# A change to a kernel

A Trainium2 kernel in Tile for eight cores. Each change is traced through the code before it is run; then its result is given, and at the end why.

## The inputs

From the reference program:

~~~python
D_MODEL = 1024
BATCH = 1
SEQ = 512
DEPTH = 1
DEC_BATCH = 1
DEC_SEQ = 1024
PAST_LEN = 128
GRID_W = 64
HEAD_DIM = 64
RMS_EPS = 1e-6
NEG_INF = -1e30
NA_HEADS = 8
NA_WIN_ROWS = 8
NA_WIN_COLS = 16
NA_COL_BLOCK = 16
NA_KEY_COLS = NA_COL_BLOCK + NA_WIN_COLS
DIFF_HEADS = 4
DIFF_Q_BLOCK = 128
DIL_PAIRS = ((128, 1), (512, 4), (2048, 16))
DIL_GROUPS = 3
DIL_HEADS = 4
DIL_Q_BLOCK = 64
A_W = NA_HEADS * HEAD_DIM
B_QK = DIFF_HEADS * 2 * HEAD_DIM
B_W = DIFF_HEADS * 2 * HEAD_DIM
C_QKV = DIL_GROUPS * DIL_HEADS * HEAD_DIM
C_W = DIL_HEADS * HEAD_DIM
N_BRANCH = 3
IN_SPLITS = (A_W, A_W, A_W, A_W, B_QK, B_QK, B_W, B_W, C_QKV, C_QKV, C_QKV, C_W, N_BRANCH * D_MODEL)
IN_WIDTH = 4 * A_W + 2 * B_QK + 2 * B_W + 3 * C_QKV + C_W + N_BRANCH * D_MODEL
kernel_name = 'hybrid_natten_diff_dilated_encoder'
_drawn_inputs = setup_float32
def setup_float32(seed: int = 0) -> dict:
    key = jax.random.key(0)
    ks = jax.random.split(key, 13)
    f32 = jnp.float32
    nrm = lambda k_, shape: jax.random.normal(k_, shape, dtype=f32)
    return {
        'x_prompt': nrm(ks[0], (BATCH, SEQ, D_MODEL)),
        'x_sample': nrm(ks[1], (DEC_BATCH, DEC_SEQ, D_MODEL)),
        'g_norm': 1.0 + 0.05 * nrm(ks[2], (DEPTH, D_MODEL)),
        'w_in': nrm(ks[3], (DEPTH, D_MODEL, IN_WIDTH)) * D_MODEL ** -0.5,
        'b_gate': 0.1 * nrm(ks[4], (DEPTH, N_BRANCH, D_MODEL)),
        'rpb': 0.1 * nrm(ks[5], (DEPTH, NA_HEADS, 2 * NA_WIN_ROWS - 1, 2 * NA_WIN_COLS - 1)),
        'lam_qk': 0.1 * nrm(ks[6], (DEPTH, 4, HEAD_DIM)),
        'g_diff': 1.0 + 0.05 * nrm(ks[7], (DEPTH, 2 * HEAD_DIM)),
        'w_br_a': nrm(ks[8], (DEPTH, A_W, D_MODEL)) * A_W ** -0.5,
        'w_br_b': nrm(ks[9], (DEPTH, B_W, D_MODEL)) * B_W ** -0.5,
        'w_br_c': nrm(ks[10], (DEPTH, C_W, D_MODEL)) * C_W ** -0.5,
        'w_out': nrm(ks[11], (DEPTH, D_MODEL, D_MODEL)) * D_MODEL ** -0.5,
        'g_final': 1.0 + 0.05 * nrm(ks[12], (D_MODEL,)),
    }
def setup_float32(seed=0):
    import zlib
    import numpy as np
    out = dict(_drawn_inputs(seed))
    spreads = {}
    factors = {'b_gate': 5.637, 'rpb': 8.0, 'g_diff': 4.317}
    for name, (base, spread) in spreads.items():
        noise = np.random.default_rng([zlib.crc32(name.encode()), seed]).standard_normal(out[name].shape)
        drawn = base * np.exp(spread * noise) if base else spread * noise
        out[name] = __import__('jax').numpy.asarray(drawn.astype(out[name].dtype))
    for name, factor in factors.items():
        out[name] = (out[name] * factor).astype(out[name].dtype)
    return out
def setup_inputs():
    return {k: jnp.asarray(v).astype(jnp.bfloat16) for k, v in setup_float32(0).items()}
~~~

## The kernel

This version passes the check below. Parts that the changes do not touch are left out, as marked.

~~~python
import numpy as np
import ml_dtypes
import concourse.bass as bass
from concourse import mybir
from concourse.libnrt import PhysicalAddress
from concourse.replica_groups import get_dma_mask_from_physical, logical_to_physical_core_id
BF = mybir.dt.bfloat16
F32 = mybir.dt.float32
F16 = mybir.dt.float16
AF = mybir.ActivationFunctionType
ALU = mybir.AluOpType
AX = mybir.AxisListType
GROUP = [list(range(8))]
NEG = -1e30
LAM_INIT = 0.2
EPS = 1e-6
def input_shard_spec():
    ax = ("core_a", "core_b", "hbm")
    return {"x_prompt": (None, ax, None), "x_sample": (None, ax, None)}
def _slopes(n):
    return 2.0 ** (-8.0 * np.arange(1, n + 1) / n)
def _table_b():
    out = np.zeros((8, 128, 1792), np.float16)
    a = np.arange(128)[:, None]
    f = np.arange(1792)[None, :]
    for c in range(8):
        out[c] = -_slopes(4)[c // 2] * np.abs(2 * a + (c % 2) - (f - 768))
    return out
# ... lines 29 to 43 left out
A_KINDS = ((0, 0, 8, 16), (0, 12, 0, 16), (8, 12, 4, 16))
A_NK = (256, 384, 384)
A_OFF = (0, 256, 640)
# ... lines 47 to 51 left out
        k0 = 4 if kind == 2 else 0
        nr = A_NK[kind] // 32
        for ci, (cb, ks) in enumerate(((0, 0), (1, 8), (3, 32))):
# ... lines 55 to 65 left out
def _sel_a():
    out = np.zeros((128, 8, 128), np.float32)
    for cb, ks in enumerate((0, 8, 24, 32)):
        for b2 in range(2):
            for rr in range(2):
                for j in range(32):
                    out[64 * rr + ks + j, cb * 2 + b2, 32 * (2 * b2 + rr) + j] = 1.0
    return out.astype(ml_dtypes.bfloat16)
C_QA, C_K0, C_KA, C_ZA, C_KB, C_QB, C_Q1, C_Q0, C_K1, C_K2, C_ZC, C_Q2, C_ZB, C_VB, C_V0, C_VA, C_V1, C_V2 = (
    0, 64, 128, 192, 256, 384, 512, 576, 640, 704, 768, 832, 896, 1024, 1152, 1216, 1280, 1344)
NW = 1408
def kernel(tc, ins, outs):
    nc = tc.nc
    spool = tc.sbuf_pool(name="const", bufs=1)
    wpool = tc.sbuf_pool(name="work", bufs=2)
    ppool = tc.psum_pool(name="ps", bufs=1)
    dpool = tc.tile_pool(name="dr", bufs=1, space=bass.MemoryType.DRAM)
    with spool as sp, wpool as wp, ppool as pp, dpool as dp:
        _body(tc, nc, ins, outs, sp, wp, pp, dp)
def _body(tc, nc, ins, outs, sp, wp, pp, dp):
    V, S, G, T, Y = nc.vector, nc.scalar, nc.gpsimd, nc.tensor, nc.sync
    load = {"v": 0.0, "s": 0.0}
    def evac(out, in_, n, scale=None, fast=False):
        cv = n * (0.6 if fast else 1.1) + 80
        cs = n * 0.87 + 110
        if load["v"] + cv <= load["s"] + cs:
            load["v"] += cv
            if scale is None:
                return V.tensor_copy(out, in_)
            return V.tensor_scalar_mul(out, in_, scale)
        load["s"] += cs
        if scale is None:
            return S.copy(out, in_)
        return S.activation(out, in_, AF.Copy, scale=scale)
    def mm_ps(shape, name, dt=F32):
        return pp.tile(shape, dt, name=name, tag="mm", bufs=2)
    with tc.block(schedule_with_timeline_sim=True):
        eps = sp.tile([128, 1], F32, name="eps")
        V.memset(eps[:], EPS)
        S.activation(eps[:], eps[:], AF.Square)
        xs = sp.tile([128, 1024], BF, name="xs", tag="xs")
        xp = sp.tile([64, 1024], BF, name="xp", tag="xp")
        Y.dma_start(out=xs[:], in_=ins["x_sample"][0])
        Y.dma_start(out=xp[:], in_=ins["x_prompt"][0])
        gn = sp.tile([128, 8], BF, name="gn")
        S.dma_start(out=gn[:], in_=ins["g_norm"][0].rearrange("(k p) -> p k", p=128))
        ident = sp.tile([128, 128], BF, name="ident")
        idt = nc.inline_tensor(np.eye(128, dtype=ml_dtypes.bfloat16), "idt")
        S.dma_start(out=ident[:], in_=idt[:, :])
        lq = sp.tile([128, 4, 64], BF, name="lq")
        S.dma_start(out=lq[:], in_=ins["lam_qk"][0:1].rearrange("o a b -> o (a b)").to_broadcast([128, 256]).rearrange("p (a b) -> p a b", a=4))
        gd = sp.tile([128, 1], BF, name="gd")
        S.dma_start(out=gd[:], in_=ins["g_diff"][0].rearrange("(p o) -> p o", o=1))
        bg = sp.tile([24, 128], BF, name="bg")
        S.dma_start(out=bg[:], in_=ins["b_gate"][0].rearrange("b (k p) -> (b k) p", p=128))
# ... lines 121 to 125 left out
        w1 = sp.tile([128, 8, 1024], BF, name="w1", tag="big3")
        w2 = sp.tile([128, 8, NW - 1024], BF, name="w2", tag="w2")
        def wc(k, col, n):
            return w1[:, k, col:col + n] if col < 1024 else w2[:, k, col - 1024:col - 1024 + n]
        def ldw(col, off, n, reg, mul):
            Y.dma_start(out=wc(slice(None), col, n), in_=win[:, :, bass.ds(reg * mul + off, n)])
        oc = lambda base, g: base + g * 256
        tabB = sp.tile([128, 1792], F16, name="tabB")
# ... lines 134 to 136 left out
        tabC = sp.tile([128, 1152], F32, name="tabC")
        tcc_ = nc.inline_tensor(_table_c(), "tabC_c")
        bias = sp.tile([128, 3, 1024], BF, name="biasA")
        selA = sp.tile([128, 8, 128], BF, name="selA", tag="selA")
        gfb = sp.tile([128, 1024], BF, name="gfb")
        mhalf = sp.tile([128, 1], F32, name="mhalf")
        V.memset(mhalf[:], -0.5)
        giS = sp.tile([128, 8, 128], BF, name="giS", tag="mTs")
        giP = sp.tile([128, 8, 64], BF, name="giP", tag="mTp")
        hS = sp.tile([128, 8, 1024], BF, name="hS", tag="big1")
        hP = sp.tile([128, 8, 512], BF, name="hP", tag="big2")
        id2 = sp.tile([128, 128], BF, name="id2")
        V.tensor_scalar_mul(id2[:], ident[:], 2.0)
        gnf = sp.tile([128, 8], F32, name="gnf")
        V.tensor_copy(gnf[:], gn[:])
        for (xt, n, gi) in ((xs, 128, giS), (xp, 64, giP)):
            ss = wp.tile([128, 1], F32, name="ss0")
            jk = wp.tile([128, 1024], BF, name="jk")
            if n == 64:
                S.activation(jk[0:n, :], xt[:], AF.Square, scale=1.0 / 32, accum_out=ss[0:n, :])
                V.tensor_scalar_add(ss[0:n, :], ss[0:n, :], EPS)
            else:
                V.tensor_tensor_reduce(out=jk[0:n, :], in0=xt[:], in1=xt[:], op0=ALU.mult, op1=ALU.add, scale=1.0 / 1024, scalar=EPS, accum_out=ss[0:n, :])
            rs = wp.tile([128, 1], F32, name="rs0")
            G.tensor_tensor(rs[0:n, :], ss[0:n, :], mhalf[0:n, :], op=ALU.pow)
            dg = wp.tile([128, 128], BF, name="dg")
            V.tensor_scalar_mul(dg[0:n, 0:n], ident[0:n, 0:n], rs[0:n, :])
            for kh in range(2):
                pt = pp.tile([128, 4, n], F32, name="pt0", tag="T", bufs=2)
                for k in range(4):
                    T.matmul(pt[:, k, :], xt[:, (4 * kh + k) * 128:(4 * kh + k + 1) * 128], dg[0:n, 0:n], start=True, stop=True)
                if kh == 0 or n == 64:
                    V.tensor_tensor(gi[:, 4 * kh:4 * kh + 4, :], pt[:], gnf[:, 4 * kh:4 * kh + 4].unsqueeze(2).to_broadcast([128, 4, n]), op=ALU.mult)
                else:
                    for k in range(4):
                        S.activation(gi[:, 4 + k, :], pt[:, k, :], AF.Copy, scale=gnf[:, 4 + k:5 + k])
        with tc.collective(replica_groups=GROUP, shared_outs=[hS[:], hP[:]], sems=3) as cc:
            for sem, ht, gi, ks in ((cc.sems[0], hS, giS, slice(0, 4)), (cc.sems[1], hS, giS, slice(4, 8)), (cc.sems[2], hP, giP, slice(0, 8))):
                inc = cc.remote_dma_broadcast_einops(ht[:, ks, :], gi[:, ks, :], remote_sem=sem, repeat="R p k t -> S p k (R t)")
                cc.wait_inc(sem, inc, acquire=[ht[:, ks, :]])
        warm = pp.tile([128, 512], F32, name="warm", tag="O", bufs=1)
        for _ in range(8):
            T.matmul(warm[:], giS[:, 0, :], giS[:, 0:4, :], start=True, stop=True)
        xrs = sp.tile([128, 1024], BF, name="xrs", tag="xs")
        xrp = sp.tile([128, 512], BF, name="xrp", tag="xp")
        for t in (selA[0:1, 0, 0:1], bias[0:1, 0, 0:1], gfb[0:1, 0:1], xrs[0:1, 0:1], xrs[64:65, 0:1], xrp[0:1, 0:1], xrp[32:33, 0:1], xrp[64:65, 0:1], xrp[96:97, 0:1]):
            G.tensor_copy(t, hS[0:1, 7, 0:1])
        V.tensor_copy(tabC[0:1, 0:1], hS[0:1, 0, 0:1])
        V.tensor_copy(tabB[0:1, 0:1], hS[0:1, 0, 0:1])
# ... lines 186 to 207 left out
        def tables_c():
            Y.dma_start(out=selA[:], in_=sA[:, :, :])
            Y.dma_start(out=bias[:], in_=mk[:, :, :])
        def tables():
            for r in range(8):
                G.dma_start(out=ub[r * 16:(r + 1) * 16, :, :], in_=band[:, :, 7 - r:23 - r, :].rearrange("p c a b -> p c (a b)"))
            for kind in range(3):
                n = A_NK[kind]
                o = 0 if kind == 2 else 128
                bv = bias[:, :, A_OFF[kind]:A_OFF[kind] + n]
                G.tensor_tensor(bv, bv, ub[:, :, o:o + n], op=ALU.add)
        ub = sp.tile([128, 3, 512], BF, name="ub", tag="recvs")
        sA = nc.inline_tensor(_sel_a(), "selA_c")
        band = sp.tile([16, 3, 23, 32], BF, name="band", tag="tg")
        def band_build():
            z = wp.tile([1, 640], BF, name="z640", bufs=1)
            V.memset(z[:], 0.0)
            rpd = dp.tile([1, 640], BF, name="rpd")
            S.dma_start(out=rpd[:], in_=z[:])
            flip = wp.tile([16, 16], BF, name="flip", bufs=1)
# ... lines 228 to 231 left out
            br = wp.tile([16, 15, 48], BF, name="br", bufs=1)
            S.dma_start(out=br[:], in_=bass.AP(tensor=rpd[:].tensor, offset=rpd[:].offset + 64 - 16, ap=[[1, 16], [31, 15], [1, 48]]))
            V.memset(band[:], 0.0)
            for lo, hi in ((0, 10), (10, 15)):
                pf = mm_ps([128, 480], "pfl")
                n = (hi - lo) * 48
                T.matmul(pf[0:16, 0:n], flip[:], br[:, lo:hi, :].rearrange("p a b -> p (a b)"), start=True, stop=True)
                pv = pf[0:16, 0:n].rearrange("p (a b) -> p a b", b=48)
                for ci in range(3):
                    V.tensor_copy(band[:, ci, 4 + lo:4 + hi, :], pv[:, :, 16 - 8 * ci:48 - 8 * ci])
        lprod = sp.tile([128, 2, 64], F32, name="lprod")
        lsum = sp.tile([128, 2], F32, name="lsum")
        V.tensor_tensor(lprod[:], lq[:, 0:4:2, :], lq[:, 1:4:2, :], op=ALU.mult)
        V.tensor_reduce(lsum[:], lprod[:], axis=AX.X, op=ALU.add)
        lexp = sp.tile([128, 2], F32, name="lexp")
        S.activation(lexp[:], lsum[:], AF.Exp)
        nlam = sp.tile([128, 1], F32, name="nlam")
        V.tensor_tensor(nlam[:], lexp[:, 1:2], lexp[:, 0:1], op=ALU.subtract)
        V.tensor_scalar_add(nlam[:], nlam[:], -LAM_INIT)
        gdf = sp.tile([128, 1], F32, name="gdf")
        V.tensor_scalar_mul(gdf[:], gd[:], 0.5 * (1.0 - LAM_INIT))
        bgf = sp.tile([128, 24], F32, name="bgf")
        pbg = pp.tile([128, 24], BF, name="pbg", tag="T", bufs=2)
        T.transpose(pbg[:], bg[:], ident[0:24, 0:24])
        V.tensor_scalar_mul(bgf[:], pbg[:], 0.5)
        sqk = sp.tile([128, 1], F32, name="sqk")
        V.memset(sqk[0:64, :], 0.125)
        V.memset(sqk[64:128, :], 1.0)
        class Seq:
            pass
        seqs = []
        for nm in ("s", "p"):
            q = Seq()
            q.nm = nm
            q.L = 1024 if nm == "s" else 512
            q.h = hS if nm == "s" else hP
            q.per = q.L // 8
            q.own = q.L // 2
# ... lines 270 to 272 left out
        def h_all(q, k, t0, n):
            return q.h[:, k, t0:t0 + n]
        def h_own(q, k, a0, n):
            return q.h[:].rearrange("p k (a two) -> p k a two", two=2)[:, k, a0:a0 + n, bass.ds(par, 1)]
        def silu(out, ps, n, p0, p1):
            th = wp.tile([128, 512], F32, name="th")
            S.activation(th[p0:p1, 0:n], ps, AF.Tanh, scale=0.5)
            V.scalar_tensor_tensor(out, th[p0:p1, 0:n], 1.0, ps, op0=ALU.add, op1=ALU.mult)
            load["v"] += n * 1.1 + 80
            load["s"] += n * 0.87 + 110
        def project(q):
            nm = q.nm
            L, own = q.L, q.own
            pack = sp.tile([128, 8 * L], BF, name="pack" + nm, tag="pack" + nm)
            pad = sp.tile([128, 4 * own], BF, name="pad" + nm)
            at = [0]
            def take(n):
                at[0] += n
                return pack[:, at[0] - n:at[0]]
            q.qak0, q.kb, q.zz = take(L), take(L), take(L)
            q.k12 = take(own)
            lo0 = at[0]
            q.qb1, q.q2p, q.q0p = take(own), take(own), take(own)
            q.zb = take(own)
            q.qb0, q.ka, q.q1p = pad[:, 0:own], pad[:, own:3 * own], pad[:, 3 * own:4 * own]
            for z in (pad[64:128, 0:own], pack[0:64, lo0:lo0 + own], pad[64:128, own:4 * own], pack[0:64, lo0 + own:lo0 + 3 * own]):
                G.tensor_copy(z[0:1, 0:1], giS[0:1, 7, 0:1])
                G.memset(z, 0.0)
            q.vb0 = take(2 * L).rearrange("p (b f) -> p b f", f=256)
            q.va = sp.tile([128, L], BF, name="va" + nm)[:].rearrange("p (g c f) -> p g c f", c=4, f=64)
            def t_all(col, fn):
                for t0 in range(0, q.L, 512):
                    ps = mm_ps([128, 512], "pj")
                    for k in range(8):
                        T.matmul(ps[:], wc(k, col, 128), h_all(q, k, t0, 512), start=(k == 0), stop=(k == 7))
                    fn(ps, t0, 512)
            def t_own(col, fn):
                n = q.own
                ps = mm_ps([128, 512], "pj")
                for k in range(8):
                    T.matmul(ps[:, 0:n], wc(k, col, 128), h_own(q, k, 0, n), start=(k == 0), stop=(k == 7))
                fn(ps, 0, n)
            def f_kaza(ps, t0, n):
                evac(q.ka[0:64, t0:t0 + n], ps[0:64, 0:n], n)
                silu(q.zz[64:128, t0:t0 + n], ps[64:128, 0:n], n, 64, 128)
            def f_zcq2(ps, t0, n):
                silu(q.zz[0:64, 0:n], ps[0:64, 0:n], n, 0, 64)
                evac(q.q2p[64:128, 0:n], ps[64:128, 0:n], n, 0.125)
            def f_qb(ps, t0, n):
                evac(q.qb0[0:64, 0:n], ps[0:64, 0:n], n, 0.125)
                evac(q.qb1[64:128, 0:n], ps[64:128, 0:n], n, 0.125)
            def f_q10(ps, t0, n):
                evac(q.q1p[0:64, 0:n], ps[0:64, 0:n], n, 0.125)
                evac(q.q0p[64:128, 0:n], ps[64:128, 0:n], n, 0.125)
            nb1 = q.own // 256
            q.nb1 = nb1
            q.v1 = sp.tile([128, 2 * nb1, 64], BF, name="v1" + nm)
            nu = q.own // 128
            q.nu = nu
            q.v2 = sp.tile([128, nu, 64], BF, name="v2" + nm)
            def proj_c12():
                t_own(C_K1, lambda ps, t0, n: evac(q.k12[:], ps[:, 0:n], n))
                t_own(C_ZC, f_zcq2)
                t_own(C_Q1, f_q10)
                vt = wp.tile([128, 512], BF, name="vt", tag="hn", bufs=2)
                t_own(C_V1, lambda ps, t0, n: evac(vt[:, 0:n], ps[:, 0:n], n))
                pt = pp.tile([128, 2 * nb1 + nu, 128], BF, name="ptv", tag="T", bufs=2)
                for c in range(2):
                    for b in range(nb1):
                        T.transpose(pt[:, c * nb1 + b, :], vt[:, 0:q.own].rearrange("p (m two) -> p m two", two=2)[:, b * 128:(b + 1) * 128, c], ident[:])
                for u in range(nu):
                    T.transpose(pt[:, 2 * nb1 + u, :], vt[:, 0:q.own].rearrange("p (n u) -> p n u", u=nu)[:, :, u], ident[:])
                evac(q.v1[:], pt[:, 0:2 * nb1, 0:64], 128 * nb1, fast=True)
                evac(q.v2[:], pt[:, 2 * nb1:, 64:128], 64 * nu, fast=True)
            def proj_qak0():
                t_all(C_QA, lambda ps, t0, n: evac(q.qak0[:].rearrange("p (b r c) -> p r b c", b=4, c=16)[:, t0 // 64:t0 // 64 + 8],
                                                   ps[:].rearrange("p (r b c) -> p r b c", b=4, c=16), n, sqk[:]))
            def proj_v():
                for b in range(q.L // 128):
                    ps = mm_ps([128, 256], "pv")
                    for k in range(8):
                        T.matmul(ps[:], h_all(q, k, b * 128, 128), wc(k, C_VB, 256), start=(k == 0), stop=(k == 7))
                    evac(q.vb0[:, b, :], ps[:], 256)
            def proj_qb():
                t_own(C_QB, f_qb)
                t_all(C_KB, lambda ps, t0, n: evac(q.kb[:, t0:t0 + n], ps[:, 0:n], n))
            def proj_zb():
                t_own(C_ZB, lambda ps, t0, n: silu(q.zb[:], ps[:, 0:n], n, 0, 128))
            def proj_a():
                t_all(C_KA, f_kaza)
                ng = q.rows // 4
                for cb in range(4):
                    ps = mm_ps([128, ng, 64], "pv")
                    for b2 in range(2):
                        T.matmul(ps[:], selA[:, cb * 2 + b2, :], q.vb0[:, b2::2, 192:256], start=(b2 == 0), stop=(b2 == 1))
                    evac(q.va[:, :, cb, :], ps[:], 64 * ng)
            q.proj_c12, q.proj_qak0, q.proj_v, q.proj_qb, q.proj_zb, q.proj_a = proj_c12, proj_qak0, proj_v, proj_qb, proj_zb, proj_a
        def softmax(ps, n, tab, m_out, l_out):
            s = wp.tile([128, 1024], F32, name="s", bufs=3)
            V.tensor_tensor_reduce(out=s[:, 0:n], in0=ps, in1=tab, op0=ALU.add, op1=ALU.max, scale=1.0, scalar=-3e38, accum_out=m_out)
            load["v"] += n * 1.05 + 130
            nmx = wp.tile([128, 1], F32, name="nmx", bufs=4)
            V.tensor_scalar_mul(nmx[:], m_out, -1.0)
            P = wp.tile([128, 1024], BF, name="P", bufs=3)
            S.activation(P[:, 0:n], s[:, 0:n], AF.Exp, bias=nmx[:], accum_out=l_out)
            load["s"] += n * 0.87 + 230
            return P
        def transp(P, n):
            nch = n // 128
            pt = pp.tile([128, 8, 128], BF, name="pt", tag="T", bufs=2)
            for j in range(nch):
                T.transpose(pt[:, j, :], P[:, j * 128:(j + 1) * 128], ident[:])
            PT = wp.tile([128, 8, 128], BF, name="PT", bufs=2)
            evac(PT[:, 0:nch, :], pt[:, 0:nch, :], n, fast=True)
            return PT
        def stages(q):
            q.hw = q.own // 8
            q.stage = sp.tile([128, 8, 3 * q.hw], BF, name="stage" + q.nm)
            q.recv = sp.tile([128, 8, 3 * q.hw], BF, name="recv" + q.nm, tag="recv" + q.nm)
            G.tensor_copy(q.stage[0:1, 0, 2 * q.hw:2 * q.hw + 1], giS[0:1, 7, 0:1])
            G.memset(q.stage[0:64, :, 2 * q.hw:3 * q.hw], 0.0)
        def unit(dst, ql, kr, n, tab, vs):
            ps = pp.tile([128, 512], F32, name="sc", tag="S", bufs=3)
            T.matmul(ps[:, 0:n], ql, kr, start=True, stop=True)
            P = softmax(ps[:, 0:n], n, tab, dst[:, 64:65], dst[:, 65:66])
            PT = transp(P, n)
            o = pp.tile([128, 64], F32, name="o", tag="O", bufs=1)
            for j in range(n // 128):
                T.matmul(o[:], PT[:, j, :], vs[j], start=(j == 0), stop=(j == n // 128 - 1))
            evac(dst[:, 0:64], o[:], 64)
        def attend_c12(q):
            nm = q.nm
            q.og = sp.tile([128, 3, q.nb, 66], F32, name="og" + nm)
            o1 = sp.tile([128, 2 * q.nb1, 66], F32, name="o1" + nm)
            o2 = sp.tile([128, q.nu, 66], F32, name="o2" + nm)
            for c in range(2):
                qv = q.q1p.rearrange("p (m two) -> p m two", two=2)[:, :, c]
                kv = q.k12.rearrange("p (m two) -> p m two", two=2)[:, :, c]
                n = q.own // 2
                for b in range(q.nb1):
                    c0 = 512 + 128 - 128 * b
                    unit(o1[:, c * q.nb1 + b, :], qv[:, b * 128:(b + 1) * 128], kv, n, tabC[:, c0:c0 + n],
                         [q.v1[:, c * q.nb1 + j, :] for j in range(q.nb1)])
            t2 = 896 if nm == "s" else 1024
            for u in range(q.nu):
                uv = lambda t: t.rearrange("p (n u) -> p n u", u=q.nu)[:, :, u]
                unit(o2[:, u, :], uv(q.q2p), uv(q.k12), 128, tabC[:, t2:t2 + 128], [q.v2[:, u, :]])
            d1 = dp.tile([q.own, 66], F32, name="d1" + nm)
            d2 = dp.tile([q.own, 66], F32, name="d2" + nm)
            for c in range(2):
                Y.dma_start(out=d1[:].rearrange("(b p two) f -> two p b f", two=2, p=128)[c], in_=o1[:, c * q.nb1:(c + 1) * q.nb1, :])
            Y.dma_start(out=d2[:].rearrange("(n u) f -> n u f", u=q.nu), in_=o2[:])
            Y.dma_start(out=q.og[:, 1, :, :], in_=d1[:].rearrange("(b p) f -> p b f", p=128))
            Y.dma_start(out=q.og[:, 2, :, :], in_=d2[:].rearrange("(b p) f -> p b f", p=128))
        def attend_c0(q):
            for i in range(q.nb):
                lo, hi = max(0, 256 * i - 128), min(q.L, 256 * i + 384)
                c0 = lo - (256 * i - 128)
                unit(q.og[:, 0, i, :], q.q0p[:, i * 128:(i + 1) * 128], q.qak0.rearrange("p (b r c) -> p r b c", b=4, c=16)[:, lo // 64:hi // 64], hi - lo, tabC[:, c0:c0 + hi - lo],
                     [q.vb0[:, j, 128:192] for j in range(lo // 128, hi // 128)])
        def merge_c(q):
            nm, nb, og = q.nm, q.nb, q.og
            M = wp.tile([128, 4], F32, name="cM")
            V.tensor_reduce(M[:, 0:nb], og[:, :, :, 64].rearrange("p g b -> p b g"), axis=AX.X, op=ALU.max)
            d = wp.tile([128, 3, 4], F32, name="cd")
            for g in range(3):
                V.tensor_tensor(d[:, g, 0:nb], og[:, g, :, 64], M[:, 0:nb], op=ALU.subtract)
            e = wp.tile([128, 3, 4], F32, name="ce")
            S.activation(e[:, :, 0:nb], d[:, :, 0:nb], AF.Exp)
            el = wp.tile([128, 3, 4], F32, name="cel")
            V.tensor_tensor(el[:, :, 0:nb], e[:, :, 0:nb], og[:, :, :, 65], op=ALU.mult)
            den = wp.tile([128, 4], F32, name="cden")
            V.tensor_reduce(den[:, 0:nb], el[:, :, 0:nb].rearrange("p g b -> p b g"), axis=AX.X, op=ALU.add)
            V.reciprocal(den[:, 0:nb], den[:, 0:nb])
            V.tensor_scalar_mul(den[:, 0:nb], den[:, 0:nb], 0.5)
            y = wp.tile([128, 4, 64], F32, name="cy")
            t = wp.tile([128, 4, 64], F32, name="ct")
            yb = sp.tile([128, nb, 128], BF, name="cyb" + nm)
            G.memset(yb[:, :, 64:128], 0.0)
            for g in range(3):
                V.tensor_tensor(e[:, g, 0:nb], e[:, g, 0:nb], den[:, 0:nb], op=ALU.mult)
                V.tensor_tensor((y if g == 0 else t)[:, 0:nb, :], og[:, g, :, 0:64], e[:, g, 0:nb].unsqueeze(2).to_broadcast([128, nb, 64]), op=ALU.mult)
                if g:
                    V.tensor_tensor((y if g == 1 else yb)[:, 0:nb, 0:64], y[:, 0:nb, :], t[:, 0:nb, :], op=ALU.add)
            load["v"] += 2500
            pt = pp.tile([128, 4, 128], BF, name="ptc", tag="T", bufs=2)
            for i in range(nb):
                T.transpose(pt[:, i, :], yb[:, i, :], ident[:])
            V.tensor_tensor(q.stage[0:64, :, q.hw:2 * q.hw], pt[0:64, 0:nb, :].rearrange("p b (s a) -> p (b s) a", a=q.hw),
                            q.zz[0:64, 0:q.own].rearrange("p (s a) -> p s a", a=q.hw), op=ALU.mult)
        yas = [sp.tile([128, 128], BF, name="ya%d" % i) for i in range(2)]
        yat = [0]
        for y in yas:
            G.memset(y[:, 0:64], 0.0)
        def attend_a(q):
            for kind, q0, k0 in (((1, 0, 0), (2, 8, 4)) if q.nm == "s" else ((0, 0, 0),)):
                n = A_NK[kind]
                nr = n // 32
                for cb in range(4):
                    ks = (0, 8, 24, 32)[cb]
                    ci = (0, 1, 1, 2)[cb]
                    ps = pp.tile([128, 512], F32, name="sc", tag="S", bufs=3)
                    ql = q.qak0[:, cb * q.rows * 16 + q0 * 16:cb * q.rows * 16 + q0 * 16 + 128]
                    kr = q.ka.rearrange("p (r c) -> p r c", c=64)[:, k0:k0 + nr, ks:ks + 32]
                    T.matmul(ps[:, 0:n], ql, kr, start=True, stop=True)
                    st = wp.tile([128, 4], F32, name="sta", bufs=4)
                    P = softmax(ps[:, 0:n], n, bias[:, ci, A_OFF[kind]:A_OFF[kind] + n], st[:, 0:1], st[:, 1:2])
                    PT = transp(P, n)
                    V.reciprocal(st[:, 2:3], st[:, 1:2])
                    V.tensor_scalar_mul(st[:, 2:3], st[:, 2:3], 0.5)
                    o = pp.tile([128, 64], F32, name="o", tag="O", bufs=1)
                    for j in range(n // 128):
                        T.matmul(o[:], PT[:, j, :], q.va[:, k0 // 4 + j, cb, :], start=(j == 0), stop=(j == n // 128 - 1))
                    y = yas[yat[0] % 2]
                    yat[0] += 1
                    evac(y[:, 64:128], o[:], 64, st[:, 2:3])
                    pt = pp.tile([128, 128], BF, name="pta", tag="T", bufs=2)
                    T.transpose(pt[:], y[:], ident[:])
                    zin = q.zz[64:128, :].rearrange("p (r c) -> p r c", c=64)[:, q0:q0 + 8, cb * 16:cb * 16 + 16]
                    hw = q.hw
                    if q.nm == "s":
                        dst = q.stage[64:128, q0 // 2:q0 // 2 + 4, hw:3 * hw].rearrange("p s (w c) -> p s w c", c=64)[:, :, :, cb * 16:cb * 16 + 16]
                        V.tensor_tensor(dst, pt[64:128, :].rearrange("p (s w c) -> p s w c", w=2, c=16), zin.rearrange("p (s w) c -> p s w c", w=2), op=ALU.mult)
                    else:
                        dst = q.stage[64:128, :, hw + cb * 16:hw + cb * 16 + 16]
                        V.tensor_tensor(dst, pt[64:128, :].rearrange("p (s c) -> p s c", c=16), zin, op=ALU.mult)
                    load["v"] += 500
        def attend_b(q, before_gate):
            L = q.L
            before_gate()
            for i in range(q.nb):
                st = wp.tile([128, 16], F32, name="stb", bufs=3)
                ss = []
                pss = {}
                for hf in range(L // 512):
                    for m in range(2):
                        ps = pp.tile([128, 512], F32, name="sc", tag="S", bufs=3)
                        pss[m, hf] = ps
                        T.matmul(ps[:], (q.qb0, q.qb1)[m][:, i * 128:(i + 1) * 128], q.kb[:, hf * 512:hf * 512 + 512], start=True, stop=True)
                        if hf == 0:
                            ss.append(wp.tile([128, 1024], F32, name="s", bufs=3))
                        f0 = 768 - 256 * i + hf * 512
                        V.tensor_tensor_reduce(out=ss[m][:, hf * 512:hf * 512 + 512], in0=ps[:], in1=tabB[:, f0:f0 + 512], op0=ALU.add, op1=ALU.max,
                                               scale=1.0, scalar=(-3e38 if hf == 0 else st[:, m:m + 1]), accum_out=st[:, m + 2 * hf:m + 2 * hf + 1])
                        load["v"] += 680
                mo = 2 * (L // 512 - 1)
                V.tensor_scalar_mul(st[:, 4:6], st[:, mo:mo + 2], -1.0)
                Ps = []
                for m in range(2):
                    P = wp.tile([128, 1024], BF, name="P", bufs=3)
                    S.activation(P[:, 0:L], ss[m][:, 0:L], AF.Exp, bias=st[:, 4 + m:5 + m], accum_out=st[:, 6 + m:7 + m])
                    load["s"] += L * 0.87 + 230
                    Ps.append(P)
                V.reciprocal(st[:, 8:10], st[:, 6:8])
                V.scalar_tensor_tensor(st[:, 10:11], st[:, 6:7], nlam[:], st[:, 9:10], op0=ALU.mult, op1=ALU.mult)
                W = wp.tile([128, 1024], BF, name="W", bufs=2)
                V.scalar_tensor_tensor(W[:, 0:L], Ps[1][:, 0:L], st[:, 10:11], Ps[0][:, 0:L], op0=ALU.mult, op1=ALU.add)
                load["v"] += L * 1.1 + 400
                PT = transp(W, L)
                o = pp.tile([128, 128], F32, name="ob", tag="O", bufs=1)
                for j in range(L // 128):
                    T.matmul(o[:], PT[:, j, :], q.vb0[:, j, 0:128], start=(j == 0), stop=(j == L // 128 - 1))
                sq = wp.tile([128, 128], F32, name="sq")
                V.tensor_scalar_mul(st[:, 14:15], st[:, 8:9], 128 ** -0.5)
                S.activation(sq[:], o[:], AF.Square, scale=st[:, 14:15], accum_out=st[:, 11:12])
                V.tensor_scalar_add(st[:, 12:13], st[:, 11:12], EPS)
                G.tensor_tensor(st[:, 12:13], st[:, 12:13], mhalf[:], op=ALU.pow)
                V.tensor_tensor(st[:, 13:14], st[:, 12:13], st[:, 8:9], op=ALU.mult)
                y = wp.tile([128, 128], BF, name="yb")
                evac(y[:], o[:], 128, st[:, 13:14])
                pt = pp.tile([128, 128], BF, name="ptb", tag="T", bufs=2)
                T.transpose(pt[:], y[:], ident[:])
                nd = 128 // q.hw
                V.scalar_tensor_tensor(q.stage[:, i * nd:(i + 1) * nd, 0:q.hw], pt[:].rearrange("p (s a) -> p s a", a=q.hw), gdf[:],
                                       q.zb[:, i * 128:(i + 1) * 128].rearrange("p (s a) -> p s a", a=q.hw), op0=ALU.mult, op1=ALU.mult)
        def exchange(q):
            with tc.collective(replica_groups=GROUP, shared_outs=[q.recv[:]], sems=1) as cc:
                (r,) = cc.sems
                inc = cc.remote_dma_broadcast_einops(q.recv[:], q.stage[:], remote_sem=r, rearrange="R p S f -> S p R f")
                cc.wait_inc(r, inc, acquire=[q.recv[:]])
            hw = q.hw
            q.a2 = sp.tile([128, 4, 2 * hw], BF, name="a2" + q.nm)
            q.c2 = sp.tile([128, 4, hw], BF, name="c2" + q.nm)
            for e in range(2):
                half = slice(64 * e, 64 * e + 64)
                Y.dma_start(out=q.a2[half, :, :], in_=q.recv[64:128, e::2, hw:3 * hw])
                Y.dma_start(out=q.c2[half, :, :], in_=q.recv[0:64, 4 * e:4 * e + 4, hw:2 * hw])
        gall = sp.tile([128, 8, 192], BF, name="gall")
        tg = sp.tile([128, 24, 192], BF, name="tg", tag="tg")
        def gates():
            V.tensor_copy(gall[:, :, 0:128].rearrange("p k (two a) -> p k a two", two=2), giS[:].rearrange("p k (a two) -> p k a two", two=2))
            V.tensor_copy(gall[:, :, 128:192].rearrange("p k (two a) -> p k a two", two=2), giP[:].rearrange("p k (a two) -> p k a two", two=2))
            wgx = sp.tile([128, 4, 8, 256], BF, name="wgx", tag="big1")
            for c in range(24):
                ps = mm_ps([128, 192], "pg")
                if c % 2 == 0:
                    if 6 <= c < 14:
                        wg = wgx[:, c // 2 - 3]
                    else:
                        wg = wp.tile([128, 8, 256], BF, name="wg", bufs=3)
                    if c < 6:
                        G.tensor_copy(wg[0:1, 0, 0:1], qs.kb[0:1, 0:1])
                    Y.dma_start(out=wg[:], in_=win[:, :, 6656 + c * 128:6656 + c * 128 + 256])
                for k in range(8):
                    T.matmul(ps[:], wg[:, k, (c % 2) * 128:(c % 2) * 128 + 128], gall[:, k, :], start=(k == 0), stop=(k == 7))
                S.activation(tg[:, c, :], ps[:], AF.Tanh, bias=bgf[:, c:c + 1], scale=0.5)
        def branches(q, wa, wb):
            hw = q.hw
            n = 2 * hw
            g0 = 0 if q.nm == "s" else 128
            per = 4
            mT = q.mT = sp.tile([128, 8, n], BF, name="mT" + q.nm, tag="mT" + q.nm)
            for grp in range(8 // per):
                pa = pp.tile([128, per, n], F32, name="pa", tag="S", bufs=3)
                pc = pp.tile([128, per, n], F32, name="pc", tag="S", bufs=3)
                pb = pp.tile([128, per, n], F32, name="pb", tag="S", bufs=3)
                for jj in range(per):
                    d = (grp * per + jj) * 128
                    for r in range(4):
                        T.matmul(pa[:, jj, :], wa[:, r, d:d + 128], q.a2[:, r, :].rearrange("p (a two) -> p two a", two=2), start=(r == 0), stop=(r == 3))
                    for r in range(2):
                        T.matmul(pc[:, jj, :], wa[:, 4 + r, d:d + 128], q.c2[:, 2 * r:2 * r + 2, :], start=(r == 0), stop=(r == 1))
                for jj in range(per):
                    d = (grp * per + jj) * 128
                    for h in range(4):
                        T.matmul(pb[:, jj, :], wb[:, h, d:d + 128], q.recv[:, 2 * h:2 * h + 2, 0:hw], start=(h == 0), stop=(h == 3))
                ms = []
                for bi, pz in enumerate((pa, pb, pc)):
                    mt = wp.tile([128, per, n], BF, name="mg%d" % bi)
                    V.scalar_tensor_tensor(mt[:], tg[:, bi * 8 + grp * per:bi * 8 + grp * per + per, g0:g0 + n], 1.0, pz[:], op0=ALU.add, op1=ALU.mult)
                    ms.append(mt)
                V.tensor_tensor(ms[0][:], ms[0][:], ms[1][:], op=ALU.add)
                V.tensor_tensor(mT[:, grp * per:(grp + 1) * per, :], ms[0][:], ms[2][:], op=ALU.add)
        def output(q, wo, gfb, gfp, xrs, xrp):
            n = 2 * q.hw
            mT = q.mT
            ssf = wp.tile([128, 4], F32, name="ssf")
            jk = wp.tile([128, 1024], BF, name="jk")
            xg = wp.tile([128, 512], F32, name="th")
            cs = (slice(0, 512), slice(512, 1024))
            def square(hf, ps):
                S.activation(jk[0:n, cs[hf]], ps, AF.Square, scale=1.0 / 32, accum_out=ssf[0:n, hf:hf + 1])
            def rstd():
                V.scalar_tensor_tensor(ssf[0:n, 2:3], ssf[0:n, 0:1], 4 * EPS, ssf[0:n, 1:2], op0=ALU.add, op1=ALU.add)
                G.tensor_tensor(ssf[0:n, 3:4], ssf[0:n, 2:3], mhalf[0:n, :], op=ALU.pow)
            if q.nm == "s":
                fo = sp.tile([128, 1024], BF, name="fos", tag="selA")
                for hf in range(2):
                    ps = mm_ps([128, 512], "pw")
                    T.matmul(ps[:], id2[:], xrs[:, cs[hf]], start=True, stop=False)
                    for k in range(8):
                        T.matmul(ps[:], mT[:, k, :], wo[:, k, cs[hf]], start=False, stop=(k == 7))
                    square(hf, ps[:])
                    if hf == 0:
                        V.tensor_tensor(xg[:], ps[:], gfb[:, cs[0]], op=ALU.mult)
                rstd()
                S.activation(fo[:, cs[0]], xg[:], AF.Copy, scale=ssf[:, 3:4])
                V.scalar_tensor_tensor(fo[:, cs[1]], ps[:], ssf[:, 3:4], gfb[:, cs[1]], op0=ALU.mult, op1=ALU.mult)
            else:
                fo = sp.tile([128, 512], BF, name="fop", tag="recvs")
                pw = mm_ps([128, 512], "pw")
                pz = [pw[64 * hf:64 * hf + 64, :] for hf in range(2)]
                for hf in range(2):
                    T.matmul(pz[hf], id2[:, 64 * hf:64 * hf + 64], xrp[:], start=True, stop=False)
                for k in range(8):
                    for hf in range(2):
                        T.matmul(pz[hf], mT[:, k, :], wo[:, k, cs[hf]], start=False, stop=(k == 7))
                S.activation(jk[:, cs[0]], pw[:], AF.Square, scale=1.0 / 32, accum_out=ssf[:, 0:1])
                for hf in range(2):
                    V.tensor_copy(ssf[64 * hf:64 * hf + 64, 1:2], ssf[64 - 64 * hf:128 - 64 * hf, 0:1])
                V.scalar_tensor_tensor(ssf[:, 2:3], ssf[:, 0:1], 4 * EPS, ssf[:, 1:2], op0=ALU.add, op1=ALU.add)
                G.tensor_tensor(ssf[:, 3:4], ssf[:, 2:3], mhalf[:], op=ALU.pow)
                V.tensor_tensor(xg[:, 0:256], pw[:, 256:512], gfp[:, 256:512], op=ALU.mult)
                V.scalar_tensor_tensor(fo[:, 0:256], pw[:, 0:256], ssf[:, 3:4], gfp[:, 0:256], op0=ALU.mult, op1=ALU.mult)
                S.activation(fo[:, 256:512], xg[:, 0:256], AF.Copy, scale=ssf[:, 3:4])
            return fo
        def deliver():
            quarters = [slice(256 * c, 256 * c + 256) for c in range(4)]
            evs = sp.tile([128, 8, 1024], BF, name="evs", tag="big1")
            evp = sp.tile([128, 8, 512], BF, name="evp", tag="packp")
            with tc.collective(replica_groups=GROUP, shared_outs=[evs[:], evp[:]], sems=6) as cc:
                for q in (qs, qp):
                    fo = fos if q is qs else output(q, *big[2:])
                    if q is qs:
                        parts = [(lambda r, c=c: evs[:, r, c], fo[:, c], sem) for c, sem in zip(quarters, cc.sems)]
                    else:
                        parts = [(lambda r, h=h: evp[h, r, :], fo[h, :], sem) for h, sem in ((slice(0, 64), cc.sems[4]), (slice(64, 128), cc.sems[5]))]
                    for arm in tc.SwitchCoreId([mybir.EngineType.Pool]):
                        rank = arm.logical % 8
                        phys = [logical_to_physical_core_id(arm.logical - rank + c, arm.node_id_4) for c in range(8)]
                        to = PhysicalAddress.from_phys(phys[0], node_id=arm.node_id_4)
                        masks = [get_dma_mask_from_physical(p, phys[0]) for p in phys]
                        arrive = sum(bin(m).count("1") for m in masks[1:])
                        for ev, src, sem in parts:
                            if rank:
                                cc.remote_dma(ev(rank), src, remote_sem=sem, pid=to.pnc, routing_id=to.rid, dma_engine_mask=masks[rank])
                        if rank == 0:
                            if q is qs:
                                cc.wait_entry_barrier(synchronizes=[])
                            for ev, src, sem in parts:
                                cc.wait_inc(sem, arrive, acquire=[ev(slice(1, 8))])
                    S.copy((evs if q is qs else evp)[:, 0, :], fo[:])
                    with tc.If(pid == 0):
                        if q is qs:
                            out = outs[1][0].rearrange("(r a two) d -> two a r d", r=8, two=2)
                            for c in quarters:
                                for two in range(2):
                                    Y.dma_start(out=out[two][:, :, c], in_=evs[two * 64:(two + 1) * 64, :, c])
                        else:
                            out = outs[0][0].rearrange("(r a two) (hf d) -> hf two a r d", r=8, two=2, hf=2)
                            for hf in range(2):
                                for two in range(2):
                                    o = 64 * hf + two * 32
                                    Y.dma_start(out=out[hf, two], in_=evp[o:o + 32, :, :])
        def big_weights():
            wa = sp.tile([128, 6, 1024], BF, name="wa", tag="big3")
            Y.dma_start(out=wa[:, 0:4, :], in_=ins["w_br_a"][0].rearrange("(k p) c -> p k c", p=128))
            for e in range(2):
                Y.dma_start(out=wa[64 * e:64 * e + 64, 4:6, :], in_=ins["w_br_c"][0, 128 * e:128 * e + 128, :].rearrange("(k p) c -> p k c", p=64))
            wb = sp.tile([128, 4, 1024], BF, name="wb", tag="big2")
            Y.dma_start(out=wb[:], in_=ins["w_br_b"][0].rearrange("(k p) c -> p k c", p=128))
            wo = sp.tile([128, 8, 1024], BF, name="wo", tag="packs")
            V.tensor_copy(wo[0:1, 0, 0:1], tg[0:1, 6, 0:1])
            Y.dma_start(out=wo[:], in_=ins["w_out"][0].rearrange("(k p) c -> p k c", p=128))
            Y.dma_start(out=gfb[:], in_=ins["g_final"].rearrange("(o d) -> o d", o=1).to_broadcast([128, 1024]))
            gfp = sp.tile([128, 512], BF, name="gfp", tag="w2")
            for hf in range(2):
                Y.dma_start(out=gfp[64 * hf:64 * hf + 64, :], in_=ins["g_final"][hf * 512:hf * 512 + 512].rearrange("(o d) -> o d", o=1).to_broadcast([64, 512]))
            src = ins["x_sample"][0].rearrange("(a two) d -> two a d", two=2)
            for two in range(2):
                Y.dma_start(out=xrs[two * 64:two * 64 + 64, :], in_=src[two])
            src = ins["x_prompt"][0].rearrange("(a two) (hf d) -> hf two a d", two=2, hf=2)
            for hf in range(2):
                for two in range(2):
                    Y.dma_start(out=xrp[64 * hf + two * 32:64 * hf + two * 32 + 32, :], in_=src[hf, two])
            return wa, wb, wo, gfb, gfp, xrs, xrp
        qs, qp = seqs
        stages(qs)
        stages(qp)
        project(qs)
        project(qp)
        qs.proj_qb()
        tables_c()
        band_build()
        tables()
        qs.proj_v()
        attend_b(qs, qs.proj_zb)
        qs.proj_c12()
        attend_c12(qs)
        qs.proj_qak0()
        attend_c0(qs)
        qs.proj_a()
        attend_a(qs)
        qp.proj_qb()
        qp.proj_v()
        merge_c(qs)
        exchange(qs)
        qp.proj_c12()
        attend_c12(qp)
        attend_b(qp, qp.proj_zb)
        qp.proj_qak0()
        qp.proj_a()
        attend_a(qp)
        attend_c0(qp)
        merge_c(qp)
        exchange(qp)
        gates()
        big = big_weights()
        branches(qs, *big[0:2])
        fos = output(qs, *big[2:])
        branches(qp, *big[0:2])
    deliver()
~~~

## The check

Each version is built for the chip and then run in the instruction-level simulator with its race detector on. The run must end, and the outputs must be finite and agree with the reference within bounds. A version can fail by a data race, a semaphore race, a deadlock, NaN or inf, wrong values, a read of memory that it has not written, or a refusal by the build. The simulator fills memory that was never written with NaN and refuses most reads of bytes that still belong to an earlier tile. Tile gives a tile its slot at its first write; tiles of one tag take their slots in the order in which the code first writes them, while other ready work may be reordered; a deadlock over slots is found when the kernel is built. The race detector takes semaphore waits and drains, with what follows from them, as order. Queue order serves between TensorE's matmuls and transposes, except in the row-tile case below; on another engine it does not order a compute instruction's write after an earlier compute instruction's read, whatever the distance. It also counts as data races, when nothing orders them, two engines on one PSUM bank and 32-partition quadrant, reads included; two matmuls from different row tiles of one tiling mode into one bank and quadrant; and two Pool instructions in which different Q7 cores both read or both write the same 16 partitions, the cores being counted from each operand's start partition. A wait on an engine's compute instruction covers its earlier compute instructions. Most reads of SBUF or PSUM bytes last written under another tensor's name are refused, padding included.

## Change 1, to the kernel above

~~~diff
--- before.py
+++ after.py
@@ -174,9 +174,9 @@
             for sem, ht, gi, ks in ((cc.sems[0], hS, giS, slice(0, 4)), (cc.sems[1], hS, giS, slice(4, 8)), (cc.sems[2], hP, giP, slice(0, 8))):
                 inc = cc.remote_dma_broadcast_einops(ht[:, ks, :], gi[:, ks, :], remote_sem=sem, repeat="R p k t -> S p k (R t)")
                 cc.wait_inc(sem, inc, acquire=[ht[:, ks, :]])
-        warm = pp.tile([128, 512], F32, name="warm", tag="O", bufs=1)
+        obank = pp.tile([128, 4, 128], F32, name="obank", tag="O", bufs=1)
         for _ in range(8):
-            T.matmul(warm[:], giS[:, 0, :], giS[:, 0:4, :], start=True, stop=True)
+            T.matmul(obank[:].rearrange("p a b -> p (a b)"), giS[:, 0, :], giS[:, 0:4, :], start=True, stop=True)
         xrs = sp.tile([128, 1024], BF, name="xrs", tag="xs")
         xrp = sp.tile([128, 512], BF, name="xrp", tag="xp")
         for t in (selA[0:1, 0, 0:1], bias[0:1, 0, 0:1], gfb[0:1, 0:1], xrs[0:1, 0:1], xrs[64:65, 0:1], xrp[0:1, 0:1], xrp[32:33, 0:1], xrp[64:65, 0:1], xrp[96:97, 0:1]):
@@ -257,6 +257,17 @@
         sqk = sp.tile([128, 1], F32, name="sqk")
         V.memset(sqk[0:64, :], 0.125)
         V.memset(sqk[64:128, :], 1.0)
+        ring = {"o": 0, "t": 0}
+        def o_slot(w):
+            ring["o"] += 1
+            return obank[:, ring["o"] % 4, 0:w]
+        tbank = [pp.tile([128, 8, 128], BF, name="tbank%d" % i, tag="T", bufs=2) for i in range(2)]
+        def t_slot(n):
+            if n > 4:
+                ring["t"] += ring["t"] % 2
+            at = ring["t"] % 4
+            ring["t"] += 2 if n > 4 else 1
+            return tbank[at // 2][:, 4 * (at % 2):4 * (at % 2) + n, :]
         class Seq:
             pass
         seqs = []
@@ -336,7 +347,7 @@
                 t_own(C_Q1, f_q10)
                 vt = wp.tile([128, 512], BF, name="vt", tag="hn", bufs=2)
                 t_own(C_V1, lambda ps, t0, n: evac(vt[:, 0:n], ps[:, 0:n], n))
-                pt = pp.tile([128, 2 * nb1 + nu, 128], BF, name="ptv", tag="T", bufs=2)
+                pt = t_slot(2 * nb1 + nu)
                 for c in range(2):
                     for b in range(nb1):
                         T.transpose(pt[:, c * nb1 + b, :], vt[:, 0:q.own].rearrange("p (m two) -> p m two", two=2)[:, b * 128:(b + 1) * 128, c], ident[:])
@@ -379,7 +390,7 @@
             return P
         def transp(P, n):
             nch = n // 128
-            pt = pp.tile([128, 8, 128], BF, name="pt", tag="T", bufs=2)
+            pt = t_slot(nch)
             for j in range(nch):
                 T.transpose(pt[:, j, :], P[:, j * 128:(j + 1) * 128], ident[:])
             PT = wp.tile([128, 8, 128], BF, name="PT", bufs=2)
@@ -396,10 +407,10 @@
             T.matmul(ps[:, 0:n], ql, kr, start=True, stop=True)
             P = softmax(ps[:, 0:n], n, tab, dst[:, 64:65], dst[:, 65:66])
             PT = transp(P, n)
-            o = pp.tile([128, 64], F32, name="o", tag="O", bufs=1)
+            o = o_slot(64)
             for j in range(n // 128):
-                T.matmul(o[:], PT[:, j, :], vs[j], start=(j == 0), stop=(j == n // 128 - 1))
-            evac(dst[:, 0:64], o[:], 64)
+                T.matmul(o, PT[:, j, :], vs[j], start=(j == 0), stop=(j == n // 128 - 1))
+            evac(dst[:, 0:64], o, 64)
         def attend_c12(q):
             nm = q.nm
             q.og = sp.tile([128, 3, q.nb, 66], F32, name="og" + nm)
@@ -455,7 +466,7 @@
                 if g:
                     V.tensor_tensor((y if g == 1 else yb)[:, 0:nb, 0:64], y[:, 0:nb, :], t[:, 0:nb, :], op=ALU.add)
             load["v"] += 2500
-            pt = pp.tile([128, 4, 128], BF, name="ptc", tag="T", bufs=2)
+            pt = t_slot(4)
             for i in range(nb):
                 T.transpose(pt[:, i, :], yb[:, i, :], ident[:])
             V.tensor_tensor(q.stage[0:64, :, q.hw:2 * q.hw], pt[0:64, 0:nb, :].rearrange("p b (s a) -> p (b s) a", a=q.hw),
@@ -480,22 +491,22 @@
                     PT = transp(P, n)
                     V.reciprocal(st[:, 2:3], st[:, 1:2])
                     V.tensor_scalar_mul(st[:, 2:3], st[:, 2:3], 0.5)
-                    o = pp.tile([128, 64], F32, name="o", tag="O", bufs=1)
+                    o = o_slot(64)
                     for j in range(n // 128):
-                        T.matmul(o[:], PT[:, j, :], q.va[:, k0 // 4 + j, cb, :], start=(j == 0), stop=(j == n // 128 - 1))
+                        T.matmul(o, PT[:, j, :], q.va[:, k0 // 4 + j, cb, :], start=(j == 0), stop=(j == n // 128 - 1))
                     y = yas[yat[0] % 2]
                     yat[0] += 1
-                    evac(y[:, 64:128], o[:], 64, st[:, 2:3])
-                    pt = pp.tile([128, 128], BF, name="pta", tag="T", bufs=2)
-                    T.transpose(pt[:], y[:], ident[:])
+                    evac(y[:, 64:128], o, 64, st[:, 2:3])
+                    pt = t_slot(1)[:, 0, :]
+                    T.transpose(pt, y[:], ident[:])
                     zin = q.zz[64:128, :].rearrange("p (r c) -> p r c", c=64)[:, q0:q0 + 8, cb * 16:cb * 16 + 16]
                     hw = q.hw
                     if q.nm == "s":
                         dst = q.stage[64:128, q0 // 2:q0 // 2 + 4, hw:3 * hw].rearrange("p s (w c) -> p s w c", c=64)[:, :, :, cb * 16:cb * 16 + 16]
-                        V.tensor_tensor(dst, pt[64:128, :].rearrange("p (s w c) -> p s w c", w=2, c=16), zin.rearrange("p (s w) c -> p s w c", w=2), op=ALU.mult)
+                        V.tensor_tensor(dst, pt[64:128].rearrange("p (s w c) -> p s w c", w=2, c=16), zin.rearrange("p (s w) c -> p s w c", w=2), op=ALU.mult)
                     else:
                         dst = q.stage[64:128, :, hw + cb * 16:hw + cb * 16 + 16]
-                        V.tensor_tensor(dst, pt[64:128, :].rearrange("p (s c) -> p s c", c=16), zin, op=ALU.mult)
+                        V.tensor_tensor(dst, pt[64:128].rearrange("p (s c) -> p s c", c=16), zin, op=ALU.mult)
                     load["v"] += 500
         def attend_b(q, before_gate):
             L = q.L
@@ -529,21 +540,21 @@
                 V.scalar_tensor_tensor(W[:, 0:L], Ps[1][:, 0:L], st[:, 10:11], Ps[0][:, 0:L], op0=ALU.mult, op1=ALU.add)
                 load["v"] += L * 1.1 + 400
                 PT = transp(W, L)
-                o = pp.tile([128, 128], F32, name="ob", tag="O", bufs=1)
+                o = o_slot(128)
                 for j in range(L // 128):
-                    T.matmul(o[:], PT[:, j, :], q.vb0[:, j, 0:128], start=(j == 0), stop=(j == L // 128 - 1))
+                    T.matmul(o, PT[:, j, :], q.vb0[:, j, 0:128], start=(j == 0), stop=(j == L // 128 - 1))
                 sq = wp.tile([128, 128], F32, name="sq")
                 V.tensor_scalar_mul(st[:, 14:15], st[:, 8:9], 128 ** -0.5)
-                S.activation(sq[:], o[:], AF.Square, scale=st[:, 14:15], accum_out=st[:, 11:12])
+                S.activation(sq[:], o, AF.Square, scale=st[:, 14:15], accum_out=st[:, 11:12])
                 V.tensor_scalar_add(st[:, 12:13], st[:, 11:12], EPS)
                 G.tensor_tensor(st[:, 12:13], st[:, 12:13], mhalf[:], op=ALU.pow)
                 V.tensor_tensor(st[:, 13:14], st[:, 12:13], st[:, 8:9], op=ALU.mult)
                 y = wp.tile([128, 128], BF, name="yb")
-                evac(y[:], o[:], 128, st[:, 13:14])
-                pt = pp.tile([128, 128], BF, name="ptb", tag="T", bufs=2)
-                T.transpose(pt[:], y[:], ident[:])
+                evac(y[:], o, 128, st[:, 13:14])
+                pt = t_slot(1)[:, 0, :]
+                T.transpose(pt, y[:], ident[:])
                 nd = 128 // q.hw
-                V.scalar_tensor_tensor(q.stage[:, i * nd:(i + 1) * nd, 0:q.hw], pt[:].rearrange("p (s a) -> p s a", a=q.hw), gdf[:],
+                V.scalar_tensor_tensor(q.stage[:, i * nd:(i + 1) * nd, 0:q.hw], pt.rearrange("p (s a) -> p s a", a=q.hw), gdf[:],
                                        q.zb[:, i * 128:(i + 1) * 128].rearrange("p (s a) -> p s a", a=q.hw), op0=ALU.mult, op1=ALU.mult)
         def exchange(q):
             with tc.collective(replica_groups=GROUP, shared_outs=[q.recv[:]], sems=1) as cc:
@@ -728,17 +739,17 @@
         merge_c(qs)
         exchange(qs)
         qp.proj_c12()
-        attend_c12(qp)
-        attend_b(qp, qp.proj_zb)
         qp.proj_qak0()
         qp.proj_a()
+        attend_c12(qp)
         attend_a(qp)
-        attend_c0(qp)
-        merge_c(qp)
-        exchange(qp)
         gates()
         big = big_weights()
         branches(qs, *big[0:2])
         fos = output(qs, *big[2:])
+        attend_b(qp, qp.proj_zb)
+        attend_c0(qp)
+        merge_c(qp)
+        exchange(qp)
         branches(qp, *big[0:2])
     deliver()
~~~

### Trace

1. The hunks in order, without judgement.
 - `warm` becomes `obank` [128, 4, 128] F32, tag "O", bufs=1, 2048 bytes per partition; the eight warm-up matmuls write it through a flattened view.
 - New `ring`, `o_slot` (four 512-byte slots in `obank`), `tbank` (two [128, 8, 128] BF tiles, tag "T") and `t_slot` are added.
 - `proj_c12`, `transp`, `merge_c`, `attend_a` and `attend_b` take transposes from `t_slot`.
 - `unit`, `attend_a` and `attend_b` take the output product from `o_slot`.
 - The driver tail moves `qp.proj_qak0()` and `qp.proj_a()` ahead of `attend_c12(qp)`. It also puts `gates()`, `big_weights()`, `branches(qs)` and `output(qs)` ahead of `attend_b(qp, qp.proj_zb)`, `attend_c0(qp)`, `merge_c(qp)` and `exchange(qp)`.

2. PSUM space. Tags: "mm" 2, "T" 2, "S" 3, "O" 1, which is 8 banks. `obank` is 4 x 128 x 4 = 2048 bytes, and one `tbank` is 8 x 128 x 2 = 2048 bytes. Both fit one bank exactly, so the count stays at 8.

3. `t_slot` by hand. First, `attend_b(qs)` asks for 8: ring 0, `at` = 0, tbank0 columns 0 to 7, ring 2. Then it asks for 1: `at` = 2, tbank1 slot 0, ring 3. The next trip asks for 8: 3 is odd, so the ring becomes 4, `at` = 0, tbank0 again. For a request of 8, `at` is always 0 or 2, so `4 * (at % 2)` is 0 and nothing overruns. `proj_c12(qs)` asks for 2*2 + 4 = 8; for qp, 2 + 2 = 4, which fits a half. `merge_c` asks for 4 and uses nb of them. Indices stay in bounds.

4. Does anything read an unwritten part of `tbank`? Each reader covers only what was transposed, for example `pt[:, 0:nch, :]`, `pt[:, 2 * nb1:, 64:128]` of a view cut to 2*nb1+nu, and `pt[0:64, 0:nb, :]`. Earlier holders of tag "T" are `pt0` and `pbg`, all finished with before the first `t_slot` write in code order. This closes.

5. Accumulation in `obank`: four slots share one bank and every group opens with `start=True`. The Trainium skill says such a matmul clears the bits of the whole 2 KiB bank in the quadrants it writes, not the data. A finished neighbour slot keeps its values, since its reader needs data only. Harm needs two groups open at once. Each group's matmuls are written together, and all accesses are to one tensor, whose same-bank accesses of different engines Tile orders. Whether the scheduler could interleave two groups on the TensorE queue is not settled by the printed lines; it stays a small risk.

6. Operands: `o` and `pt` are now access patterns used directly, for example `pt[64:128].rearrange("p (s w c) -> p s w c", ...)` on a 2-D slice of 128 columns: w=2, c=16, s=4. `S.activation(sq[:], o, ...)` reads 128 F32 columns. These are shape-consistent.

7. Driver order: which tiles share a tag across the move? `hP` has tag "big2", and `wb` in `big_weights` has tag "big2". `w1` has tag "big3", and `wa` has tag "big3". Pool `sp` has bufs=1, so each pair shares one slot. Is every reader of `hP` and `w1` now ahead of `big_weights()`?
 - `qp.proj_qb`, `qp.proj_v`, `qp.proj_c12`, `qp.proj_qak0` and `qp.proj_a` are ahead.
 - `qp.proj_zb` is passed to `attend_b(qp, qp.proj_zb)` and runs at `before_gate()`. That call now stands after `output(qs, *big[2:])`.
 - `proj_zb` is `t_own(C_ZB, ...)`: it multiplies `wc(k, 896, 128)`, which is `w1[:, k, 896:1024]`, by `h_own(q, k, 0, 256)` from `hP`. Both old tiles are still needed.

8. Could the scheduler save this by issuing `proj_zb` early? A slot is freed only by a release that depends on all accessors of the old tile, so the DMAs into `wa` and `wb` wait for `proj_zb`'s matmuls. Those matmuls write a "pj" tile from `mm_ps`, tag "mm", bufs=2, and tiles of one tag are first written in code order. Ahead of it stand the 24 `pg` tiles of `gates()`, then the two `pw` tiles of `output(qs)`, then `pj`.
 - The `pg` tiles depend on `wgx`, `wg`, `gall` and `bgf`, none of them on `wb`; they drain.
 - `pw` for hf=0 and hf=1 take both slots. The first matmul of each needs only `id2` and `xrs`, so both can be filled.
 - Freeing `pw` hf=0 needs `T.matmul(ps[:], mT[:, k, :], wo[:, k, cs[hf]], ...)`, then `square` and the product with `gfb`.
 - `mT` of qs comes from `branches(qs)`, which reads `wa[:, r, d:d + 128]` and `wb[:, h, d:d + 128]`.

9. The cycle is therefore: `wb` load waits for the release of `hP`; that waits for `proj_zb`; its `pj` waits for the release of `pw` hf=0; that waits for `mT`; that waits for `branches(qs)`; that waits for `wb`. The same ring goes through `w1` and `wa`. No edge depends on timing, so reordering of ready work does not break it.

10. Remaining tags of the move. `wgx` ("big1") follows `hS`, whose readers are all ahead. `wo` ("packs") follows qs's pack, last read in qs's attention and merge. `gfp` ("w2") follows `w2`; `proj_zb` ends at column 1024 and does not touch it. `fos` ("selA") follows `qp.proj_a`. `mTs` follows `giS`, last read in `gates`. These close.

11. Weighing. The PSUM rings check out apart from a slight interleaving doubt. The slot cycle in steps 8 and 9 holds on every schedule and would be met when slots are assigned, before any value is computed. The forecast is a deadlock over slots, expected at build.

Verdict before the run: it deadlocks (chance of passing: 3 in 100).

### Result

The version deadlocked.

~~~text
concourse.bass_interp.DeadlockException: Deadlock detected!
Tile wa_1755 (needed by I-1756, InstDMACopy from kernel.py::700) is waiting for a slot of tag 'big3' of pool 'const' (bufs=1); all of that tag's slots are held by w1_127.
Tile wb_1759 (needed by I-1760, InstDMACopy from kernel.py::704) is waiting for a slot of tag 'big2' of pool 'const' (bufs=1); all of that tag's slots are held by hP_141.
Tile pj_1908 (needed by I-1909, InstMatmult from kernel.py::324) is waiting for a slot of tag 'mm' of pool 'ps' (bufs=2); all of that tag's slots are held by pw_1881, pw_1893.
If the tiles on a line above must be live at the same time, raise bufs= for their tag or give some of them another tag.
Core 0, ins I-1778, InstMatmult from kernel.py::603 deadlocked waiting for instruction I-1756, InstDMACopy from kernel.py::700 to complete in instruction I-1778
Core 0, ins I-1779, InstMatmult from kernel.py::603 deadlocked waiting for instruction I-1756, InstDMACopy from kernel.py::700 to complete in instruction I-1779
Core 0, ins I-1779, InstMatmult from kernel.py::603 deadlocked waiting for instruction I-1778, InstMatmult from kernel.py::603 to start in instruction I-1779
Core 0, ins I-1780, InstMatmult from kernel.py::603 deadlocked waiting for instruction I-1779, InstMatmult from kernel.py::603 to start in instruction I-1780
Core 0, ins I-1782, InstMatmult from kernel.py::605 deadlocked waiting for instruction I-1758, InstDMACopy from kernel.py::702 to complete in instruction I-1782
Core 0, ins I-1782, InstMatmult from kernel.py::605 deadlocked waiting for instruction I-1757, InstDMACopy from kernel.py::702 to complete in instruction I-1782
Core 0, ins I-1782, InstMatmult from kernel.py::605 deadlocked waiting for instruction I-1778, InstMatmult fro
~~~

## Trying a fix

Steps 7 to 9 found this: `wa_1755` and `wb_1759` wait for `w1_127` and `hP_141`, while `pj_1908` of `qp.proj_zb` waits for `pw_1881` and `pw_1893`. The moved `attend_b(qp, qp.proj_zb)` set it off; the projection must precede `gates()`. The message's tail is cut.

~~~diff
--- before.py
+++ after.py
@@ -742,4 +742,5 @@
         qp.proj_qak0()
         qp.proj_a()
+        qp.proj_zb()
         attend_c12(qp)
         attend_a(qp)
@@ -748,5 +749,5 @@
         branches(qs, *big[0:2])
         fos = output(qs, *big[2:])
-        attend_b(qp, qp.proj_zb)
+        attend_b(qp, lambda: None)
         attend_c0(qp)
         merge_c(qp)
~~~

The last `pj` is now written before the `pg` and `pw` tiles, so `w1` and `hP` can be released without `wa` or `wb`. `zb` already has its columns in the pack, and PSUM stays at 8 banks. In `obank` each group's evacuation should hold back the next group's matmuls, which keeps groups from interleaving. What remains is a fault hidden behind the deadlock, in the shared banks or the later `exchange(qp)`; a pass is likely. Chance of passing: 86 in 100.

The patched version passed the check.

The pass confirms that the ring is gone and that no second fault shows in `obank`, `tbank` or the later `exchange(qp)`; the patched version was not run on a chip. The patch cures the fault. It gives up only the late `qp.proj_zb()`; the rest of `attend_b` stays after `output(qs)`. The try's "must precede `gates()`" is too strong: by slot order, a call between `gates()` and `big_weights()` would also do.

## Why change 1 failed

The deciding rule, stated under "The check", is that tiles of one tag are first written in code order, so a `pj` tile written after the two `pw` tiles cannot take a slot ahead of them. Before the change, `attend_b(qp, qp.proj_zb)` stood above `gates()`. The last readers of `w1` and `hP` therefore had their slots ahead of the `pw` tiles and waited for neither `wa` nor `wb`.

On a chip. The build stops while the instructions are being ordered, so no program exists and nothing reaches a chip.

The trace in hindsight. Steps 7 to 9 decided it, and they hold: the deferred reader was found and the ring was followed through the two "mm" slots.

One statement in step 10 is false: qs's pack is not last read in qs's attention and merge. `gates()` reads `qs.kb[0:1, 0:1]`, which lies in that pack, in the `G.tensor_copy` into `wg` for `c < 6`. That read still precedes `big_weights()`, so the tag "packs" closes all the same.

Step 5 left a doubt about interleaved groups in `obank`. The code closes it: the product of each group from `o_slot` is read by another engine before the next group is written, and Tile orders two engines' accesses to one bank of one tensor. The next group's matmuls thus wait for that read, which waits for the whole earlier group. The patched version keeps `obank`, `o_slot` and step 6's operand views, and it passed.

To carry over. When a call is moved past the first write of a tile that reuses a one-slot tag, list every reader of the old tile, deferred callbacks such as `before_gate` included, and check that none needs a slot queued behind tiles whose release waits for the new tile.
